# A change to a kernel

A Trainium2 kernel in raw Bass. Each change is traced through the code before it is run; then its result is given, and at the end why.

## The inputs

From the reference program:

~~~python
D_MODEL = 1024
BATCH = 1
SEQ = 512
DEPTH = 1
DEC_BATCH = 8
DEC_SEQ = 4
PAST_LEN = 4096
PAGE_SIZE = 128
D_MIX = D_MODEL
D_MLSTM = D_MIX // 2
MH = 4
DH = D_MLSTM // MH
D_S5 = D_MIX // 4
S5_CH = 16
S5_G = D_S5 // S5_CH
S5_P = 64
D_CONV = D_MIX - D_MLSTM - D_S5
CONV_W = 3
D_FF = ((8 * D_MODEL // 3 + 127) // 128) * 128
CHUNK = 64
EPS = 1e-6
SPLIT_SIZES = (D_MLSTM, D_MLSTM, D_MLSTM, D_MLSTM, MH, MH, D_S5, D_CONV, D_CONV, D_CONV)
PROJ_W = sum(SPLIT_SIZES)
kernel_name = "hymba_style_mlstm_s5_shortconv_macaron"
_drawn_inputs = setup_inputs
def setup_inputs(seed: int = 0) -> dict:
    key = jax.random.key(seed)
    ks = jax.random.split(key, 32)
    f32 = jnp.float32
    nrm = lambda k, shp, s: jax.random.normal(k, shp, f32) * s
    L = DEPTH
    a_im = jnp.broadcast_to(jnp.pi * jnp.arange(S5_P, dtype=f32), (L, S5_G, S5_P))
    fg_base = jnp.broadcast_to(jnp.linspace(3.0, 6.0, MH, dtype=f32), (L, MH))
    return {
        "x_prompt": nrm(ks[0], (BATCH, SEQ, D_MODEL), 1.0),
        "x_sample": nrm(ks[1], (DEC_BATCH, DEC_SEQ, D_MODEL), 1.0),
        "state_mlstm_C": nrm(ks[2], (L, DEC_BATCH, MH, DH, DH), 0.1),
        "state_mlstm_n": nrm(ks[3], (L, DEC_BATCH, MH, DH), 0.1),
        "state_mlstm_m": nrm(ks[4], (L, DEC_BATCH, MH), 0.5),
        "state_s5_re": nrm(ks[5], (L, DEC_BATCH, S5_G, S5_P), 0.5),
        "state_s5_im": nrm(ks[6], (L, DEC_BATCH, S5_G, S5_P), 0.5),
        "state_conv": nrm(ks[7], (L, DEC_BATCH, CONV_W - 1, D_CONV), 1.0),
        "ffn1_w1": nrm(ks[8], (L, D_MODEL, D_FF), D_MODEL ** -0.5),
        "ffn1_w3": nrm(ks[9], (L, D_MODEL, D_FF), D_MODEL ** -0.5),
        "ffn1_w2": nrm(ks[10], (L, D_FF, D_MODEL), D_FF ** -0.5),
        "ffn2_w1": nrm(ks[11], (L, D_MODEL, D_FF), D_MODEL ** -0.5),
        "ffn2_w3": nrm(ks[12], (L, D_MODEL, D_FF), D_MODEL ** -0.5),
        "ffn2_w2": nrm(ks[13], (L, D_FF, D_MODEL), D_FF ** -0.5),
        "norm_g": 1.0 + nrm(ks[14], (L, 6, D_MODEL), 0.02),
        "w_in": nrm(ks[15], (L, D_MODEL, PROJ_W), D_MODEL ** -0.5),
        "ig_bias": nrm(ks[16], (L, MH), 0.1),
        "fg_bias": fg_base + nrm(ks[17], (L, MH), 0.1),
        "s5_a_re": -0.5 + nrm(ks[18], (L, S5_G, S5_P), 0.01),
        "s5_a_im": a_im + nrm(ks[19], (L, S5_G, S5_P), 0.01),
        "s5_log_dt": jax.random.uniform(ks[20], (L, S5_G), f32, math.log(0.001), math.log(0.1)),
        "s5_b_re": nrm(ks[21], (L, S5_G, S5_P, S5_CH), (2 * S5_CH) ** -0.5),
        "s5_b_im": nrm(ks[22], (L, S5_G, S5_P, S5_CH), (2 * S5_CH) ** -0.5),
        "s5_c_re": nrm(ks[23], (L, S5_G, S5_CH, S5_P), (2 * S5_P) ** -0.5),
        "s5_c_im": nrm(ks[24], (L, S5_G, S5_CH, S5_P), (2 * S5_P) ** -0.5),
        "s5_d": nrm(ks[25], (L, D_S5), 1.0),
        "w_glu": nrm(ks[26], (L, D_S5, D_S5), D_S5 ** -0.5),
        "conv_w": nrm(ks[27], (L, CONV_W, D_CONV), CONV_W ** -0.5),
        "mix_g": 1.0 + nrm(ks[28], (L, D_MIX), 0.02),
        "w_out": nrm(ks[29], (L, D_MIX, D_MODEL), D_MIX ** -0.5),
    }
def setup_inputs(seed=0):
    import zlib
    import numpy as np
    out = dict(_drawn_inputs(seed))
    spreads = {}
    factors = {}
    for name, (base, spread) in spreads.items():
        noise = np.random.default_rng([zlib.crc32(name.encode()), seed]).standard_normal(out[name].shape)
        drawn = base * np.exp(spread * noise) if base else spread * noise
        out[name] = __import__('jax').numpy.asarray(drawn.astype(out[name].dtype))
    for name, factor in factors.items():
        out[name] = (out[name] * factor).astype(out[name].dtype)
    return out
~~~

## The kernel

This version passes the check below. Parts that the changes do not touch are left out, as marked.

~~~python
from contextlib import ExitStack
import numpy as np
import concourse.bass as bass
from concourse import mybir
F32 = mybir.dt.float32
F32R = mybir.dt.float32r
I32 = mybir.dt.int32
ALU = mybir.AluOpType
ACT = mybir.ActivationFunctionType
P = 128
D_MODEL, SEQ, DEC_BATCH, DEC_SEQ = 1024, 512, 8, 4
MH, DH, S5_G, S5_P, S5_CH, D_CONV, CONV_W = 4, 128, 16, 64, 16, 256, 3
D_FF = 2816
EPS = 1e-6
TS = DEC_BATCH * DEC_SEQ
T = SEQ + TS
HALF = T // 2
KD = D_MODEL // P
FT = D_FF // P
PARTS = (8, 8, 6)
assert sum(PARTS) == FT
UNIT = KD * P
NT = SEQ // P
NTT = NT + 1
# ... lines 25 to 27 left out
WBLK = [sum(SEQ - P * i for i in range(j)) for j in range(NT + 1)]
WCOL = WBLK[NT] + P
BIG = 3.0e38
MAGIC = 12582912.0
M_GATE, M_U, M_Q, M_K, M_V, M_CG, M_HC, M_BG, M_O, M_END = 0, 1, 3, 7, 11, 15, 17, 19, 21, 25
FFN_UNITS = 2 * FT + KD * len(PARTS)
MIX_BASE = FFN_UNITS
OUT_BASE = MIX_BASE + M_END
FFN2_BASE = OUT_BASE + KD
PRM = {}
# ... lines 38 to 41 left out
    PRM[_n] = (_at, _at + _w)
    _at += _w
NPRM = _at
# ... lines 45 to 49 left out
NCST = _at
NCST2 = MH * P + CH
PI_BELOW = 3.1415925
INV_2PI = 0.15915494309189535
C1, C2, C3 = 6.28125, 0.0019350051879882812, 3.0199159819e-07
LN2_HI, LN2_LO, LOG2E = 0.693359375, -2.12194440e-4, 1.4426950408889634
def build(nc, A):
    with ExitStack() as ctx:
        place = [(nc.sbuf_base + 31) // 32 * 32]
        def sb(name, shape, dt=F32, at=None):
            n = int(np.prod(shape[1:])) * 4
            if at is None:
                at = place[0]
                place[0] += (n + 31) // 32 * 32
            return nc.alloc_sbuf_tensor_at(name, shape, dt, offset=at)
        def sem(name):
            return ctx.enter_context(nc.semaphore(name))
        ps = ctx.enter_context(nc.psum_tensor("ps", [P, 8, 512], F32))
        psf = ps[:].rearrange("p b c -> p (b c)")
        x = sb("x", [P, KD, T])
        xh = sb("xh", [P, KD, T], F32R)
        xl = sb("xl", [P, KD, T], F32R)
# ... lines 72 to 74 left out
        act_t = sb("act_t", [P, 2, T])
# ... lines 76 to 81 left out
        prm = sb("prm", [P, NPRM])
        cst = sb("cst", [P, NCST])
        gpost = sb("gpost", [P, 3, KD])
        stat = sb("stat", [P, 64])
# ... lines 86 to 114 left out
        mbc_at = arena_at + 4 * used[0]
# ... lines 116 to 120 left out
        cols = mix("cols", 60)
# ... lines 122 to 128 left out
        ang = sb("ang", [P, 5, CH], at=arena_at + 4 * hid_end)
        angd = sb("angd", [P, SJ, CH], at=arena_at + 4 * (hid_end + 5 * CH))
# ... lines 131 to 136 stand in the diff
        sn = sb("sn", [P, 2, MH, P], at=y_at + 4 * 2048)
        vw = sb("vw", [P, 2, NT, P + 1], at=y_at + 4 * 3072)
# ... lines 139 to 146 left out
        prm_ = {n: prm[:, a:b] for n, (a, b) in PRM.items()}
        cst_ = {n: cst[:, a:b] for n, (a, b) in CST.items()}
        ident, ones = cst_["ident"], cst_["ones"]
        norm_g = prm_["norm_g"].rearrange("p (n k) -> p n k", n=6)
# ... lines 151 to 153 left out
        h0 = prm_["h0"].rearrange("p (r j b) -> p r j b", r=2, j=SJ)
        conv0 = prm_["conv0"].rearrange("p (c b w) -> p c b w", c=2, w=2)
# ... lines 156 to 161 stand in the diff
        def pair(b):
            return ps[:, b:b + 2, 0:HALF]
# ... lines 164 to 169 left out
        split_done = sem("split_done")
        unit_used = sem("unit_used")
# ... lines 172 to 177 stand in the diff
        h_lo = sem("h_lo")
# ... lines 179 to 181 left out
        xsq_ready = sem("xsq_ready")
        xsq_used = sem("xsq_used")
        x_new = sem("x_new")
        stat_done = sem("stat_done")
        var_ready = sem("var_ready")
# ... lines 187 to 192 stand in the diff
        out_dma = sem("out_dma")
        m_out = sem("m_out")
        dve_chain = sem("dve_chain")
        pool_chain = sem("pool_chain")
        s5_par = sem("s5_par")
# ... lines 198 to 242 left out
        block = ctx.enter_context(nc.Block())
# ... lines 244 to 277 stand in the diff
                if i == 22:
                    spe.wait_ge(hst_ready, SJ)
                    spe.wait_ge(prod_ready, SJ)
                    spe.dma_start(cs[:], A["cT"]).then_inc(cs_in, 16)
                    spe.wait_ge(s5_out, 1)
                    store(A["o_ps5"], s5o[:])
                    store(A["o_ss5"], s5so[:])
                if i == 24:
# ... lines 286 to 293 stand in the diff
            spe.wait_ge(st_evac, MH)
# ... lines 295 to 301 stand in the diff
                store(A["o_yT"][:, kk], x[:, kk])
            spe.wait_ge(m_out, 16)
# ... lines 304 to 318 stand in the diff
                if last:
                    act.wait_ge(y_evac, yb + m + 3)
                    act.wait_ge(ysq_used, qb + m + 1)
                    nc.scalar.activation(act_t[:, s], y[:, m, :], ACT.Square).then_inc(ysq_ready, 1)
            def angles(n):
                for _ in range(n):
                    j = cnt["e"]
                    cnt["e"] += 1
                    act.wait_ge(ang_ready, j + 1)
                    nc.scalar.activation(ei[:, j], angd[:, j], ACT.Sin, scale=2 * PI_BELOW).then_inc(e_sin, 1)
                    nc.scalar.activation(er[:, j], angd[:, j], ACT.Sin, scale=PI_BELOW).then_inc(e_sin, 1)
                    act.wait_ge(e_sin, 3 * j + 2)
                    nc.scalar.activation(er[:, j], er[:, j], ACT.Square).then_inc(e_sin, 1)
            def ffn(f, u0, hb, yb, qb, before):
                prev = before
                for p, n in enumerate(PARTS):
                    last = p == len(PARTS) - 1
# ... lines 336 to 338 left out
                    split(u0, u0 % 2, half(0))
                    prev[0]()
# ... lines 341 to 360 stand in the diff
                            down_evac(2 * i - 2 + c, c, yb, qb, last)
                    prev = [lambda yb=yb, last=last: down_evac(6, 0, yb, qb, last),
                            lambda yb=yb, last=last: down_evac(7, 1, yb, qb, last)]
                    u0 = u1 + KD
# ... lines 365 to 370 stand in the diff
                act.wait_ge(var_ready, n + 1)
                nc.scalar.activation(stat[:, 8:8 + w], stat[:, 0:w], ACT.Sqrt).then_inc(std_ready, 1)
            def square(src, wait):
                n = cnt["sq"]
                cnt["sq"] += 1
                wait()
                if n >= 2:
                    act.wait_ge(xsq_used, n - 1)
                nc.scalar.activation(act_t[:, n % 2], src, ACT.Square).then_inc(xsq_ready, 1)
# ... lines 380 to 386 stand in the diff
                    if n_x is None:
                        square(x[:, kk], lambda: act.wait_ge(x_in[kk // 2], 16))
                    else:
                        square(x[:, kk], lambda: act.wait_ge(x_new, n_x + kk + 1))
# ... lines 391 to 399 stand in the diff
            mix_split(0)
            tail[0]()
# ... lines 402 to 527 left out
                out_sq(m - 2)
# ... lines 529 to 535 stand in the diff
            root()
        @block.vector
        def _(dve):
            V = nc.vector
            chain = [0]
            def link(ins):
                chain[0] += 1
                ins.then_inc(dve_chain, 1)
                dve.wait_ge(dve_chain, chain[0])
            def note(ins):
                chain[0] += 1
# ... lines 547 to 560 stand in the diff
            def down_evac(m, s, yb, qb, u, p, last, banks):
                dve.wait_ge(unit_used, u + 3)
                if p == 0:
                    V.tensor_copy(halves(y[:, m, :]), pair(banks)).then_inc(y_evac, 1)
                else:
                    dve.wait_ge(y_evac, yb + m - KD + 3)
                    V.tensor_tensor(halves(y[:, m, :]), pair(banks), halves(y[:, m, :]), ALU.add).then_inc(y_evac, 1)
                if last:
# ... lines 569 to 575 stand in the diff
                    lo_part(u0, u0 % 2)
                    prev[0]()
# ... lines 578 to 595 stand in the diff
                            m = 2 * i - 2 + c
                            down_evac(m, c, yb, qb, u1 + m, p, last, 2 * c)
                    prev = [lambda yb=yb, p=p, last=last, u1=u1: down_evac(6, 0, yb, qb, u1 + 6, p, last, 0),
                            lambda yb=yb, p=p, last=last, u1=u1: down_evac(7, 1, yb, qb, u1 + 7, p, last, 2)]
                    u0 = u1 + KD
# ... lines 601 to 603 left out
            def scale_col(bank, width):
                n = cnt["norm"]
                cnt["norm"] += 1
                dve.wait_ge(stat_done, n + 1)
                V.tensor_scalar(stat[:, 0:NTT], ps[:, bank, 0:NTT], 1.0 / width, EPS, ALU.mult, ALU.add).then_inc(var_ready, 1)
                dve.wait_ge(std_ready, n + 1)
                V.reciprocal(stat[:, 16:16 + NTT], stat[:, 8:8 + NTT]).then_inc(rcol_ready, 1)
                dve.wait_ge(bc_done, n + 1)
# ... lines 612 to 614 left out
            def scaled(tiles):
                last = None
                for kk, write in tiles:
# ... lines 618 to 625 left out
                    last = (kk, e)
                lo_of(*last)
            def pre_norm(g):
                scale_col(3, D_MODEL)
                bc = psf[:, 6 * 512:6 * 512 + T]
                def write(kk):
# ... lines 632 to 639 stand in the diff
                        note(V.tensor_tensor(y[:, kk], y[:, kk], bc, ALU.mult))
                        done = chain[0]
                    if kk:
                        dve.wait_ge(dve_chain, before)
# ... lines 644 to 657 stand in the diff
                link(V.tensor_scalar(par(S0), src, LOG2E, MAGIC, ALU.mult, ALU.add))
                link(V.tensor_scalar(par(S0), par(S0), -MAGIC, None, ALU.add))
                link(V.tensor_scalar(par(S0), par(S0), -126.0, 127.0, ALU.max, ALU.min))
                link(V.scalar_tensor_tensor(par(S1), par(S0), -LN2_HI, src, ALU.mult, ALU.add))
                link(V.scalar_tensor_tensor(par(S1), par(S0), -LN2_LO, par(S1), ALU.mult, ALU.add))
                link(V.tensor_scalar(par(S2), par(S1), 1.0 / 5040, None, ALU.mult))
                for c in (720, 120, 24, 6, 2, 1):
                    link(V.scalar_tensor_tensor(par(S2), par(S2), 1.0 / c, par(S1), ALU.add, ALU.mult))
                link(V.tensor_scalar(par(S3).bitcast(I32), par(S0), 127.0, 8388608.0, ALU.add, ALU.mult))
                link(V.scalar_tensor_tensor(out, par(S2), 1.0, par(S3), ALU.add, ALU.mult))
            def reduce(out, src, parts):
# ... lines 669 to 705 stand in the diff
                    gate.n += 1
                    ins.then_inc(gv, 1)
# ... lines 708 to 922 left out
            def out_evac(m):
# ... lines 924 to 927 left out
                V.tensor_tensor(acc[:], acc[:], act_t[:, m % 2], ALU.add).then_inc(ysq_used, 1)
            for m in range(2, KD):
                u = OUT_BASE + m
                lo_part(u, u % 2)
# ... lines 932 to 944 stand in the diff
            chain = [0]
            def link(ins):
                chain[0] += 1
                ins.then_inc(pool_chain, 1)
                pool.wait_ge(pool_chain, chain[0])
            def note(ins):
                chain[0] += 1
                ins.then_inc(pool_chain, 1)
            def settle():
                pool.wait_ge(pool_chain, chain[0])
            def signal(s_):
                settle()
                G.memset(stat[:, 61:62], 0.0).then_inc(s_, 1)
            def par(r):
# ... lines 959 to 965 stand in the diff
                turns, whole, rest, small = (ang[:, n] for n in range(4))
# ... lines 967 to 1094 left out
                                     sbc[:, h, DEC_SEQ - 1::DEC_SEQ].unsqueeze(2).to_broadcast([P, DEC_BATCH, P]), ALU.mult))
                signal(cdec_ready)
# ... lines 1097 to 1104 stand in the diff
                    for i, (w, a) in enumerate(((wh, a_hi), (wh, a_lo), (wl, a_hi))):
                        for s in range(2):
# ... lines 1107 to 1125 stand in the diff
                            pe.wait_ge(split_done, u0 + 2 * i + c + 3)
                            pe.wait_ge(y_evac, yb + 2 * i + c + 1)
                            unit((u0 + c) % 2, 2 * c, n, hh, hl,
                                 (lambda kk: pe.wait_ge(h_lo, hb + kk + 1)) if c == 0 else None)
                    u0 += KD
                    hb += n
                    yb += KD
            def token_sums(src, bank, first, last):
                for c in range(NTT):
                    lo = P * c if c < NT else LAST
# ... lines 1136 to 1167 stand in the diff
            def gate_spread():
                pe.wait_ge(gv, 13)
                pe.wait_ge(ga, 8)
                pe.wait_ge(bus_evac, 4)
                for h in range(MH):
                    ins = mm(ps[:, 4 + h, :], sel[0:MH, h * P:(h + 1) * P], row(R_M, 0, SEQ), start=True, stop=True)
# ... lines 1174 to 1258 left out
            for h in range(MH):
# ... lines 1260 to 1270 stand in the diff
            for h in range(MH + 1):
                if h < MH:
# ... lines 1273 to 1280 left out
                    for b in range(DEC_BATCH):
                        c = slice(b * DEC_SEQ, (b + 1) * DEC_SEQ)
                        ins = mm(ps[:, 5, c], cs[:, h, b], qs[:, c], start=(b == 0), stop=False, skip_group_check=True)
                    ins.then_inc(inter_done, 1)
                    pe.wait_ge(st_evac, h)
                    pe.wait_ge(vw_ready, h + 1)
# ... lines 1287 to 1300 stand in the diff
                    own = wgt[0:TS, h, WBLK[NT]:]
                    mm(ps[:, 5, 0:TS], sn[0:TS, 1, h], own[:, P - TS:], start=False, stop=True, skip_group_check=True)
                    for a in range(NT):
                        for jb in range(a + 1):
                            at = WBLK[jb] + P * (a - jb)
                            mm(ps[:, 5, TS + a:TS + a + 1], wgt[:, h, at:at + P], ones, start=False, stop=(jb == a),
                               skip_group_check=True)
                    mm(ps[:, 5, TS + NT:TS + NTT], own, ones[0:TS], start=False, stop=False, skip_group_check=True)
# ... lines 1309 to 1315 stand in the diff
                        mm(ps[:, 7, 0:P + 1], kn[:, h, a], vw[:, h % 2, a], start=(a == 0), stop=(a == NT - 1))
                    mm(ps[:, 7, P + 8:P + 8 + DEC_BATCH], sn[0:TS, 0, h], wkm[0:TS, h], start=True, stop=True)\
                        .then_inc(st_done, 1)
            for m in range(KD):
# ... lines 1320 to 1330 stand in the diff
    return w.reshape(rows, P, cols, P).transpose(2, 1, 0, 3).reshape(cols, P, rows * P)
# ... lines 1332 to 1359 left out
    xs = np.concatenate([np.asarray(i["x_prompt"])[0], np.asarray(i["x_sample"]).reshape(TS, D_MODEL)])
    out["xT"] = _features(xs)
    for f in range(2):
        w1, w3, w2 = (g(f"ffn{f + 1}_{w}") for w in ("w1", "w3", "w2"))
# ... lines 1364 to 1367 left out
    at = np.cumsum([0, dm, dm, dm, dm, MH, MH, 256, 256, 256, 256])
# ... lines 1369 to 1372 left out
    out["win"] = _tiles(np.concatenate([gate, u_, q_, k_, v_, c_, h_, b_, o_], axis=1), KD, M_END)
    order = lambda a: np.concatenate([a[768:1024], a[512:768], a[0:512]])
    out["wout"] = _tiles(order(g("w_out")), KD, KD)
    prm = np.zeros((P, NPRM), np.float32)
# ... lines 1377 to 1408 left out
    A = {n: nc.dram_tensor(n, a.shape, F32, kind="ExternalInput").ap() for n, a in arrays.items()}
    for n, shape in _OUTS.items():
        A[n] = nc.dram_tensor(n, shape, F32, kind="ExternalOutput").ap()
# ... lines 1412 to 1426 left out
~~~

## The check

Each version is built for the chip and then run in the instruction-level simulator with its race detector on. The run must end, and the outputs must be finite and agree with the reference within bounds. A version can fail by a data race, a semaphore race, a deadlock, NaN or inf, wrong values, a read of memory that it has not written, or a refusal by the build. The simulator fills memory that was never written with NaN and refuses most reads of bytes that still belong to an earlier tile.

## Change 1, to the kernel above

~~~diff
--- before.py
+++ after.py
@@ -131,6 +131,7 @@
         cst2 = sb("cst2", [P, NCST2], at=cg_at)
         sel, tpos = cst2[:, 0:MH * P], cst2[:, MH * P:]
         acc = sb("acc", [P, T], at=mbc_at)
+        bcs = sb("bcs", [P, T], at=mbc_at + 4 * T)
         pst = sb("pst", [P, MH, P + 1], at=hs_at)
         rows = sb("rows", [P, 8, T], at=y_at)
         kn = sb("kn", [P, MH, NT, P], at=y_at)
@@ -156,6 +157,7 @@
         n0 = prm_["n0"].rearrange("p (h b) -> p h b", h=MH)
         m0 = prm_["m0"][0:MH, :]
         R_G, R_F, R_E, R_B, R_GM, R_M, R_KEEP, R_BND = range(8)
+        R_IN = 24
         LRE, DT, THETA, MAG, FF, FHI, FLO, IDEN, AR, AI, FRE, FIM, S0, S1, S2, S3, S4, S5 = range(18)
         def halves(t):
             return t.rearrange("p (a c) -> p a c", a=2)
@@ -172,6 +174,8 @@
         xf_ready = sem("xf_ready")
         xh_ready = sem("xh_ready")
         xl_ready = sem("xl_ready")
+        a_ready = sem("a_ready")
+        bc_evac = sem("bc_evac")
         silu_ready = sem("silu_ready")
         h_ready = sem("h_ready")
         h_hi = sem("h_hi")
@@ -187,6 +191,8 @@
         std_ready = sem("std_ready")
         rcol_ready = sem("rcol_ready")
         bc_done = sem("bc_done")
+        gain_in = sem("gain_in")
+        cst_in = sem("cst_in")
         prm_in = sem("prm_in")
         x_in = [sem(f"x_in{i}") for i in range(4)]
         cs_in = sem("cs_in")
@@ -244,34 +250,41 @@
         OUTS_N = [0]
         @block.sync
         def _(spe):
-            spe.dma_start(prm[:], A["prm"]).then_inc(prm_in, 16)
-            for i in range(4):
-                spe.dma_start(x[:, 2 * i:2 * i + 2], A["xT"][:, 2 * i:2 * i + 2]).then_inc(x_in[i], 16)
-            spe.dma_start(cst[:], A["cst"]).then_inc(prm_in, 16)
-            spe.dma_start(cst2[:], A["cst2"]).then_inc(prm_in, 16)
-            def load(u, par, src, half_u, cols=UNIT):
+            def load(u, par, src, cols=UNIT):
                 spe.wait_ge(split_done, u + 1)
                 spe.dma_start(raw[par][:, 0:cols], src).then_inc(raw_full[par], 16)
             def ffn(f, u0):
                 w13, w2 = A[f"w13_{f}"], A[f"w2_{f}"]
                 k0 = 0
                 for n in PARTS:
-                    with spe.Fori(0, n) as i:
+                    first = 1 if f == 0 and k0 == 0 else 0
+                    with spe.Fori(first, n) as i:
                         for c in range(2):
-                            load(u0 + 2 * i + c, (u0 + c) % 2, w13[2 * k0 + 2 * i + c], None)
+                            load(u0 + 2 * i + c, (u0 + c) % 2, w13[2 * k0 + 2 * i + c])
                     u0 += 2 * n
                     with spe.Fori(0, KD // 2) as i:
                         for c in range(2):
-                            load(u0 + 2 * i + c, (u0 + c) % 2, w2[2 * i + c, :, k0 * P:(k0 + n) * P], None, n * P)
+                            load(u0 + 2 * i + c, (u0 + c) % 2, w2[2 * i + c, :, k0 * P:(k0 + n) * P], n * P)
                     u0 += KD
                     k0 += n
             def store(dst, src):
                 spe.dma_start(dst, src).then_inc(out_dma, 16)
                 OUTS_N[0] += 1
+            gains = slice(0, PRM["norm_g"][1])
+            spe.dma_start(prm[:, gains], A["prm"][:, gains]).then_inc(gain_in, 16)
+            spe.dma_start(x[:, 0:2], A["xT"][:, 0:2]).then_inc(x_in[0], 16)
+            load(0, 0, A["w13_0"][0])
+            for i in range(1, 4):
+                spe.dma_start(x[:, 2 * i:2 * i + 2], A["xT"][:, 2 * i:2 * i + 2]).then_inc(x_in[i], 16)
+                if i == 1:
+                    spe.dma_start(cst[:], A["cst"]).then_inc(cst_in, 16)
+            load(1, 1, A["w13_0"][1])
+            spe.dma_start(prm[:, gains.stop:], A["prm"][:, gains.stop:]).then_inc(prm_in, 16)
+            spe.dma_start(cst2[:], A["cst2"]).then_inc(prm_in, 16)
             ffn(0, 0)
             for i in range(M_END):
                 u = MIX_BASE + i
-                load(u, u % 2, A["win"][i], None)
+                load(u, u % 2, A["win"][i])
                 if i == 9:
                     spe.wait_ge(gv, 13)
                     spe.dma_start(A["o_m"], row(R_E, SEQ - 1, T)).then_inc(m_out, 16)
@@ -286,8 +299,8 @@
                     spe.wait_ge(outc_ready, 2)
                     store(A["o_pconv"], zp[:, :, SEQ:SEQ + 2])
                     store(A["o_sconv"], zs[:, :, :, DEC_SEQ:DEC_SEQ + 2])
-            load(OUT_BASE, OUT_BASE % 2, A["wout"][0], None)
-            load(OUT_BASE + 1, (OUT_BASE + 1) % 2, A["wout"][1], None)
+            load(OUT_BASE, OUT_BASE % 2, A["wout"][0])
+            load(OUT_BASE + 1, (OUT_BASE + 1) % 2, A["wout"][1])
             for h in range(MH):
                 spe.wait_ge(cps_used, 2 * h + 2)
                 store(A["o_sC"][:, h], cs[:, h])
@@ -295,7 +308,7 @@
             store(A["o_pC"], pst[:])
             store(A["o_sn"], nst[:])
             for m in range(2, KD):
-                load(OUT_BASE + m, (OUT_BASE + m) % 2, A["wout"][m], None)
+                load(OUT_BASE + m, (OUT_BASE + m) % 2, A["wout"][m])
             ffn(1, FFN2_BASE)
             for kk in range(KD):
                 spe.wait_ge(x_new, 2 * KD + kk + 1)
@@ -304,15 +317,15 @@
             spe.wait_ge(out_dma, 16 * OUTS_N[0])
         @block.scalar
         def _(act):
-            cnt = {"norm": 0, "xs": 0, "ysq": 0, "e": 0, "sq": 0}
+            cnt = {"norm": 0, "xs": 0, "xf": 0, "bc": 0, "e": 0, "sq": 0}
             def split(u, par, half, cols=UNIT):
                 act.wait_ge(raw_full[par], 16 * (half + 1))
                 act.wait_ge(unit_used, u + 1)
                 nc.scalar.copy(wh[par][:, 0:cols], raw[par][:, 0:cols]).then_inc(hi_done, 1)
-            def up_evac(hm, m, s, u_w3, mi):
-                act.wait_ge(unit_used, u_w3 + 3)
-                act.wait_ge(h_ready, hm + 1)
-                nc.scalar.activation(halves(act_t[:, s]), pair(4 * s), ACT.Silu).then_inc(silu_ready, 1)
+            def silu(hm, s):
+                act.wait_ge(a_ready, hm + 1)
+                nc.scalar.activation(act_t[:, s], act_t[:, s], ACT.Silu).then_inc(silu_ready, 1)
+            def hidden_hi(hm, s, mi):
                 act.wait_ge(h_ready, hm + 3)
                 nc.scalar.copy(hh[:, mi, :], dve_t[:, s]).then_inc(h_hi, 1)
             def down_evac(m, s, yb, qb, last):
@@ -341,20 +354,28 @@
                     split(u0 + 1, (u0 + 1) % 2, half(1))
                     prev[1]()
                     split(u0 + 2, u0 % 2, half(2))
+                    if p == 0:
+                        scales_out()
+                    silu(hb, 0)
                     split(u0 + 3, (u0 + 1) % 2, half(3))
-                    up_evac(hb, 0, 0, u0 + 1, 0)
+                    hidden_hi(hb, 0, 0)
                     with act.Fori(1, n // 2) as i:
                         for c in range(4):
                             split(u0 + 4 * i + c, (u0 + c) % 2, (u0 + c) // 2 + 2 * i)
+                            mi, s = 2 * i - 1 + c // 2, (c // 2 + 1) % 2
                             if c % 2:
-                                mi = 2 * i - 1 + c // 2
-                                up_evac(hb + mi, None, (c // 2 + 1) % 2, u0 + 2 * mi + 1, mi)
+                                hidden_hi(hb + mi, s, mi)
+                            else:
+                                silu(hb + mi, s)
                     u1 = u0 + 2 * n
-                    if f == 0:
-                        angles((2, 1, 1)[p])
+                    if f == 0 and p:
+                        angles(2)
                     split(u1, u1 % 2, u1 // 2, n * P)
+                    silu(hb + n - 1, 1)
                     split(u1 + 1, (u1 + 1) % 2, (u1 + 1) // 2, n * P)
-                    up_evac(hb + n - 1, None, 1, u1 - 1, n - 1)
+                    hidden_hi(hb + n - 1, 1, n - 1)
+                    if last:
+                        sqrt_table()
                     with act.Fori(1, KD // 2) as i:
                         for c in range(2):
                             split(u1 + 2 * i + c, (u1 + c) % 2, (u1 + c) // 2 + i, n * P)
@@ -365,6 +386,8 @@
                     hb += n
                     yb += KD
                 return prev
+            def sqrt_table():
+                nc.scalar.activation(stat[0:1, 62:63], stat[0:1, 62:63], ACT.Sqrt)
             def root(w=NTT):
                 n = cnt["norm"]
                 cnt["norm"] += 1
@@ -380,7 +403,8 @@
             def hi_part(kk):
                 e = cnt["xs"]
                 cnt["xs"] += 1
-                act.wait_ge(xf_ready, e + 1)
+                cnt["xf"] += 1
+                act.wait_ge(xf_ready, cnt["xf"])
                 nc.scalar.copy(xh[:, kk], dve_t[:, e % 2]).then_inc(xh_ready, 1)
             def pre_norm(n_x):
                 for kk in range(KD):
@@ -391,9 +415,24 @@
                 root()
                 for kk in range(KD):
                     hi_part(kk)
-            nothing = [lambda: None, lambda: None]
-            pre_norm(None)
-            tail = ffn(0, 0, 0, 0, 0, nothing)
+            def inputs(g, ready):
+                for kk in range(KD):
+                    ready(kk)
+                    nc.scalar.activation(xh[:, kk], x[:, kk], ACT.Copy, scale=norm_g[:, g, kk:kk + 1]).then_inc(xh_ready, 1)
+                    cnt["xs"] += 1
+                    square(x[:, kk], lambda: None)
+                root()
+            def scales_out():
+                cnt["bc"] += 1
+                act.wait_ge(bc_done, cnt["norm"])
+                nc.scalar.copy(bcs[:], psf[:, 6 * 512:6 * 512 + T]).then_inc(bc_evac, 1)
+            def x_loaded(kk):
+                if kk == 0:
+                    act.wait_ge(gain_in, 16)
+                    act.wait_ge(split_done, 2)
+                    sqrt_table()
+                act.wait_ge(x_in[kk // 2], 16)
+            tail = ffn(0, 0, 0, 0, 0, [lambda: None, lambda: inputs(0, x_loaded)])
             def mix_split(i):
                 u = MIX_BASE + i
                 split(u, u % 2, u // 2)
@@ -529,7 +568,7 @@
             def before_ffn2():
                 out_sq(7)
                 root()
-                pre_norm(KD)
+                inputs(4, lambda kk: act.wait_ge(x_new, KD + kk + 1))
             tail = ffn(1, FFN2_BASE, FT, 32, 2 * KD, [lambda: out_sq(6), before_ffn2])
             tail[0]()
             tail[1]()
@@ -547,14 +586,18 @@
                 ins.then_inc(dve_chain, 1)
             def settle():
                 dve.wait_ge(dve_chain, chain[0])
-            cnt = {"norm": 0, "xs": 0, "ysq": 0}
+            cnt = {"norm": 0, "xs": 0, "bc": 0}
             def lo_part(u, par, cols=UNIT):
                 dve.wait_ge(hi_done, u + 1)
                 V.tensor_tensor(wl[par][:, 0:cols], raw[par][:, 0:cols], wh[par][:, 0:cols].bitcast(F32),
                                 ALU.subtract).then_inc(split_done, 1)
-            def up_evac(hm, s, u_w3, mi):
+            def up_first(hm, s, u):
+                dve.wait_ge(unit_used, u + 3)
+                dve.wait_ge(h_ready, hm + 1)
+                V.tensor_tensor(halves(act_t[:, s]), pair(4 * s), halves(bcs[:]), ALU.mult).then_inc(a_ready, 1)
+            def up_second(hm, s, u, mi):
                 dve.wait_ge(silu_ready, hm + 1)
-                dve.wait_ge(unit_used, u_w3 + 3)
+                dve.wait_ge(unit_used, u + 3)
                 V.tensor_tensor(halves(dve_t[:, s]), pair(4 * s + 2), halves(act_t[:, s]), ALU.mult).then_inc(h_ready, 1)
                 dve.wait_ge(h_hi, hm + 1)
                 V.tensor_tensor(hl[:, mi, :], dve_t[:, s], hh[:, mi, :].bitcast(F32), ALU.subtract).then_inc(h_lo, 1)
@@ -569,7 +612,7 @@
                     dve.wait_ge(ysq_ready, qb + m + 1)
                     dve.wait_ge(ysq_used, qb + m + 2)
                     V.tensor_tensor(acc[:], acc[:], act_t[:, s], ALU.add).then_inc(ysq_used, 1)
-            def ffn(f, u0, hb, yb, qb, before):
+            def ffn(f, u0, hb, yb, qb, before, between=lambda p, n: None):
                 prev = before
                 for p, n in enumerate(PARTS):
                     last = p == len(PARTS) - 1
@@ -578,18 +621,29 @@
                     lo_part(u0 + 1, (u0 + 1) % 2)
                     prev[1]()
                     lo_part(u0 + 2, u0 % 2)
+                    if p == 0:
+                        cnt["bc"] += 1
+                        dve.wait_ge(bc_evac, cnt["bc"])
+                    up_first(hb, 0, u0)
+                    between(p, 0)
                     lo_part(u0 + 3, (u0 + 1) % 2)
-                    up_evac(hb, 0, u0 + 1, 0)
+                    up_second(hb, 0, u0 + 1, 0)
+                    between(p, 1)
                     with dve.Fori(1, n // 2) as i:
                         for c in range(4):
                             lo_part(u0 + 4 * i + c, (u0 + c) % 2)
+                            mi, s = 2 * i - 1 + c // 2, (c // 2 + 1) % 2
                             if c % 2:
-                                mi = 2 * i - 1 + c // 2
-                                up_evac(hb + mi, (c // 2 + 1) % 2, u0 + 2 * mi + 1, mi)
+                                up_second(hb + mi, s, u0 + 2 * mi + 1, mi)
+                            else:
+                                up_first(hb + mi, s, u0 + 2 * mi)
                     u1 = u0 + 2 * n
                     lo_part(u1, u1 % 2, n * P)
+                    up_first(hb + n - 1, 1, u1 - 2)
+                    between(p, 2)
                     lo_part(u1 + 1, (u1 + 1) % 2, n * P)
-                    up_evac(hb + n - 1, 1, u1 - 1, n - 1)
+                    up_second(hb + n - 1, 1, u1 - 1, n - 1)
+                    between(p, 3)
                     with dve.Fori(1, KD // 2) as i:
                         for c in range(2):
                             lo_part(u1 + 2 * i + c, (u1 + c) % 2, n * P)
@@ -632,8 +686,37 @@
                     return lambda out: V.scalar_tensor_tensor(out, x[:, kk], norm_g[:, g, kk:kk + 1], bc, ALU.mult,
                                                               ALU.mult).then_inc(xf_ready, 1)
                 scaled([(kk, write(kk)) for kk in range(KD)])
-            def post_norm(g):
-                scale_col(6, D_MODEL)
+            def inputs(g, ready):
+                for kk in range(KD):
+                    ready(kk)
+                    dve.wait_ge(xh_ready, cnt["xs"] + 1)
+                    V.scalar_tensor_tensor(xl[:, kk], x[:, kk], norm_g[:, g, kk:kk + 1], xh[:, kk].bitcast(F32), ALU.mult,
+                                           ALU.subtract).then_inc(xl_ready, 1)
+                    cnt["xs"] += 1
+                token_scale(7, D_MODEL, R_IN)
+            def token_scale(bank, width, at):
+                n = cnt["norm"]
+                cnt["norm"] += 1
+                dve.wait_ge(stat_done, n + 1)
+                V.tensor_scalar(stat[:, 0:NTT], ps[:, bank, 0:NTT], 1.0 / width, EPS, ALU.mult, ALU.add).then_inc(var_ready, 1)
+                dve.wait_ge(std_ready, n + 1)
+                r_in = stat[:, at:at + NTT]
+                V.reciprocal(r_in, stat[:, 8:8 + NTT]).then_inc(rcol_ready, 1)
+                dve.wait_ge(rcol_ready, n + 1)
+                link(V.scalar_tensor_tensor(stat[:, at + 8:at + 8 + NTT], r_in, 1.0 / D_MODEL, r_in, ALU.mult, ALU.mult))
+            def ffn_scale(bank):
+                n = cnt["norm"]
+                cnt["norm"] += 1
+                dve.wait_ge(stat_done, n + 1)
+                link(V.tensor_tensor(stat[:, 0:NTT], ps[:, bank, 0:NTT], stat[:, R_IN + 8:R_IN + 8 + NTT], ALU.mult))
+                V.tensor_scalar(stat[:, 0:NTT], stat[:, 0:NTT], 1.0, EPS, ALU.mult, ALU.add).then_inc(var_ready, 1)
+                dve.wait_ge(std_ready, n + 1)
+                link(V.reciprocal(stat[:, 8:8 + NTT], stat[:, 8:8 + NTT]))
+                V.tensor_tensor(stat[:, 16:16 + NTT], stat[:, 8:8 + NTT], stat[:, R_IN:R_IN + NTT], ALU.mult)\
+                    .then_inc(rcol_ready, 1)
+                dve.wait_ge(bc_done, n + 1)
+            def post_norm(g, scale):
+                scale()
                 bc = psf[:, 4 * 512:4 * 512 + T]
                 for kk in range(KD + 1):
                     if kk < KD:
@@ -644,14 +727,13 @@
                         V.scalar_tensor_tensor(x[:, kk - 1], y[:, kk - 1], gpost[:, g, kk - 1:kk], x[:, kk - 1],
                                                ALU.mult, ALU.add).then_inc(x_new, 1)
                     before = done
-            V.memset(stat[:, 56:57], 0.0).then_inc(split_done, 2)
+            V.memset(stat[:, 62:64], 0.0).then_inc(split_done, 2)
             V.memset(stat[:, 57:58], 0.0).then_inc(unit_used, 2)
             V.memset(stat[:, 58:59], 0.0).then_inc(h_ready, 2)
             V.memset(stat[:, 59:60], 0.0).then_inc(y_evac, 2)
             V.memset(stat[:, 60:61], 0.0).then_inc(ysq_used, 2)
             note(V.memset(acc[:], 0.0))
             note(V.memset(cbd[:], 0.0))
-            note(V.memset(stat[:, 63:64], 0.0))
             def par(r):
                 return s5p[:, r, :]
             def exp_to(out, src):
@@ -669,37 +751,47 @@
                 link(V.scalar_tensor_tensor(out, par(S0), -parts[0], src, ALU.mult, ALU.add))
                 for c in parts[1:]:
                     link(V.scalar_tensor_tensor(out, par(S0), -c, out, ALU.mult, ALU.add))
-            dve.wait_ge(prm_in, 48)
-            settle()
             a_im = prm_["a_im"]
-            link(V.tensor_scalar(par(LRE), prm_["a_re"], -1e-4, None, ALU.min))
-            exp_to(par(DT), prm_["log_dt"])
-            link(V.tensor_tensor(par(THETA), a_im, par(DT), ALU.mult))
-            link(V.tensor_tensor(par(S4), par(LRE), par(DT), ALU.mult))
-            exp_to(par(MAG), par(S4))
-            link(V.tensor_scalar(par(S0), par(THETA), INV_2PI, MAGIC, ALU.mult, ALU.add))
-            link(V.tensor_scalar(par(S0), par(S0), -MAGIC, None, ALU.add))
-            reduce(par(S4), par(THETA), (C1, C2, C3))
-            link(V.tensor_scalar(par(FF), par(S4), INV_2PI, None, ALU.mult))
-            link(V.tensor_scalar(par(S0), par(FF), 4096.0, MAGIC, ALU.mult, ALU.add))
-            link(V.tensor_scalar(par(FHI), par(S0), -MAGIC, 1.0 / 4096, ALU.add, ALU.mult))
-            link(V.tensor_copy(par(S0), par(FHI)))
-            reduce(par(S5), par(S4), (C1, C2, C3))
-            link(V.tensor_scalar(par(FLO), par(S5), INV_2PI, None, ALU.mult))
-            link(V.tensor_tensor(par(S0), par(LRE), par(LRE), ALU.mult))
-            link(V.tensor_tensor(par(S1), a_im, a_im, ALU.mult))
-            link(V.tensor_tensor(par(S0), par(S0), par(S1), ALU.add))
-            link(V.tensor_scalar(gpost[:, 0], norm_g[:, 1], 0.5, None, ALU.mult))
-            link(V.tensor_scalar(gpost[:, 1], norm_g[:, 3], 1.0, None, ALU.mult))
-            link(V.tensor_scalar(gpost[:, 2], norm_g[:, 5], 0.5, None, ALU.mult))
-            V.reciprocal(par(IDEN), par(S0)).then_inc(s5_par, 1)
-            pre_norm(0)
-            tail = ffn(0, 0, 0, 0, 0, [lambda: None, lambda: None])
+            def s5_scalars(p, n):
+                if p:
+                    return
+                if n == 0:
+                    dve.wait_ge(prm_in, 32)
+                    settle()
+                    note(V.tensor_scalar(gpost[:, 0], norm_g[:, 1], 0.5, None, ALU.mult))
+                    note(V.tensor_scalar(gpost[:, 1], norm_g[:, 3], 1.0, None, ALU.mult))
+                    note(V.tensor_scalar(gpost[:, 2], norm_g[:, 5], 0.5, None, ALU.mult))
+                    link(V.tensor_scalar(par(LRE), prm_["a_re"], -1e-4, None, ALU.min))
+                    exp_to(par(DT), prm_["log_dt"])
+                elif n == 1:
+                    link(V.tensor_tensor(par(THETA), a_im, par(DT), ALU.mult))
+                    link(V.tensor_tensor(par(S4), par(LRE), par(DT), ALU.mult))
+                    exp_to(par(MAG), par(S4))
+                elif n == 2:
+                    link(V.tensor_scalar(par(S0), par(THETA), INV_2PI, MAGIC, ALU.mult, ALU.add))
+                    link(V.tensor_scalar(par(S0), par(S0), -MAGIC, None, ALU.add))
+                    reduce(par(S4), par(THETA), (C1, C2, C3))
+                    link(V.tensor_scalar(par(FF), par(S4), INV_2PI, None, ALU.mult))
+                    link(V.tensor_scalar(par(S0), par(FF), 4096.0, MAGIC, ALU.mult, ALU.add))
+                    link(V.tensor_scalar(par(FHI), par(S0), -MAGIC, 1.0 / 4096, ALU.add, ALU.mult))
+                    link(V.tensor_copy(par(S0), par(FHI)))
+                    reduce(par(S5), par(S4), (C1, C2, C3))
+                    link(V.tensor_scalar(par(FLO), par(S5), INV_2PI, None, ALU.mult))
+                else:
+                    link(V.tensor_tensor(par(S0), par(LRE), par(LRE), ALU.mult))
+                    link(V.tensor_tensor(par(S1), a_im, a_im, ALU.mult))
+                    link(V.tensor_tensor(par(S0), par(S0), par(S1), ALU.add))
+                    V.reciprocal(par(IDEN), par(S0)).then_inc(s5_par, 1)
+            def x_loaded(kk):
+                if kk == 0:
+                    dve.wait_ge(gain_in, 16)
+                dve.wait_ge(x_in[kk // 2], 16)
+            tail = ffn(0, 0, 0, 0, 0, [lambda: None, lambda: inputs(0, x_loaded)], s5_scalars)
             lo_part(MIX_BASE, MIX_BASE % 2)
             tail[0]()
             lo_part(MIX_BASE + 1, (MIX_BASE + 1) % 2)
             tail[1]()
-            post_norm(0)
+            post_norm(0, lambda: ffn_scale(6))
             pre_norm(2)
             def gate(s):
                 def step(ins):
@@ -932,13 +1024,13 @@
                 out_evac(m - 2)
             def before_ffn2():
                 out_evac(7)
-                post_norm(1)
-                link(V.memset(acc[:], 0.0))
-                pre_norm(4)
+                post_norm(1, lambda: scale_col(6, D_MODEL))
+                note(V.memset(acc[:], 0.0))
+                inputs(4, lambda kk: None)
             tail = ffn(1, FFN2_BASE, FT, 32, 2 * KD, [lambda: out_evac(6), before_ffn2])
             tail[0]()
             tail[1]()
-            post_norm(2)
+            post_norm(2, lambda: ffn_scale(6))
         @block.gpsimd
         def _(pool):
             G = nc.gpsimd
@@ -959,7 +1051,7 @@
                 return s5p[:, r, :]
             def madd(out, src, a, b):
                 return G.tensor_scalar(out, src, a, b, ALU.mult, ALU.add)
-            pool.wait_ge(prm_in, 48)
+            pool.wait_ge(prm_in, 32)
             pool.wait_ge(s5_par, 1)
             tp = tpos
             for j in range(SJ):
@@ -1097,8 +1189,8 @@
         @block.tensor
         def _(pe):
             mm = nc.tensor.matmul
-            cnt = {"norm": 0, "sq": 0, "post": 0}
-            def unit(par, bank, n, a_hi, a_lo, wait_k=None):
+            cnt = {"norm": 0, "sq": 0, "post": 0, "bc": 0}
+            def unit(par, bank, n, a_hi, a_lo, wait_k=None, after_k=None):
                 for kk in range(n):
                     if wait_k:
                         wait_k(kk)
@@ -1107,19 +1199,31 @@
                             last = mm(ps[:, bank + s, 0:HALF], w[par][:, kk * P:(kk + 1) * P],
                                       a[:, kk, s * HALF:(s + 1) * HALF], start=(kk == 0 and i == 0),
                                       stop=(kk == n - 1 and i == 2))
+                    if after_k and kk < n - 1:
+                        after_k(kk)
                 last.then_inc(unit_used, 1)
+                if after_k:
+                    after_k(n - 1)
             def ffn(u0, hb, yb, e0):
+                def up(u, h, c, wait_k=None, after_k=None):
+                    pe.wait_ge(split_done, u + c + 3)
+                    if c % 2 == 0:
+                        pe.wait_ge(h_ready, h + c // 2 + 1)
+                    unit((u0 + c) % 2, 2 * c, KD, xh, xl, wait_k, after_k)
                 for p, n in enumerate(PARTS):
-                    with pe.Fori(0, n // 2) as i:
+                    if p == 0:
+                        up(u0, hb, 0, lambda kk: pe.wait_ge(xl_ready, e0 + kk + 1), lambda kk: squares(kk, KD, 7))
+                        up(u0, hb, 1)
+                        spread(R_IN, 6, 7, 0)
+                        up(u0, hb, 2)
+                        cnt["bc"] += 1
+                        pe.wait_ge(bc_evac, cnt["bc"])
+                        up(u0, hb, 3)
+                    with pe.Fori(1 if p == 0 else 0, n // 2) as i:
                         for c in range(4):
-                            par, s = (u0 + c) % 2, c // 2
-                            pe.wait_ge(split_done, u0 + 4 * i + c + 3)
-                            if c % 2 == 0:
-                                pe.wait_ge(h_ready, hb + 2 * i + s + 1)
-                            if s == 0 and p:
+                            if c < 2 and p:
                                 pe.wait_ge(y_evac, yb + 1 + c)
-                            first = p == 0 and c == 0
-                            unit(par, 2 * c, KD, xh, xl, (lambda kk: pe.wait_ge(xl_ready, e0 + kk + 1)) if first else None)
+                            up(u0 + 4 * i, hb + 2 * i, c)
                     u0 += 2 * n
                     with pe.Fori(0, KD // 2) as i:
                         for c in range(2):
@@ -1136,32 +1240,32 @@
                     ins = mm(ps[:, bank, c:c + 1], src[:, lo:lo + P], ones, start=(first and c == 0), stop=last,
                              skip_group_check=True)
                 return ins
-            def squares(n, bank):
-                for i in range(n):
-                    pe.wait_ge(xsq_ready, cnt["sq"] + 1)
-                    ins = token_sums(act_t[:, cnt["sq"] % 2], bank, i == 0, i == n - 1)
-                    cnt["sq"] += 1
-                    ins.then_inc(xsq_used, 1)
-                mm(ps[:, bank, NTT:NTT + 1], ident, ones, start=False, stop=True, skip_group_check=True).then_inc(stat_done, 1)
-            def spread(bank, bank_s, col_s):
+            def squares(i, n, bank):
+                pe.wait_ge(xsq_ready, cnt["sq"] + 1)
+                token_sums(act_t[:, cnt["sq"] % 2], bank, i == 0, i == n - 1).then_inc(xsq_used, 1)
+                cnt["sq"] += 1
+                if i == n - 1:
+                    mm(ps[:, bank, NTT:NTT + 1], ident, ones, start=False, stop=True, skip_group_check=True)\
+                        .then_inc(stat_done, 1)
+            def spread(col, bank, bank_s, col_s):
                 n = cnt["norm"]
                 cnt["norm"] += 1
                 pe.wait_ge(rcol_ready, n + 1)
                 for c in range(NTT):
                     w = P if c < NT else TS
                     out = ps[:, bank, P * c:P * c + P] if c < NT else ps[:, bank_s, col_s:col_s + TS]
-                    ins = mm(out, stat[:, 16 + c:17 + c].to_broadcast([P, P]), ident[:, P - w:P], start=True, stop=True)
+                    ins = mm(out, stat[:, col + c:col + 1 + c].to_broadcast([P, P]), ident[:, P - w:P], start=True, stop=True)
                 ins.then_inc(bc_done, 1)
             def pre_norm():
-                squares(KD, 3)
-                spread(6, 7, 0)
+                for kk in range(KD):
+                    squares(kk, KD, 3)
+                spread(16, 6, 7, 0)
             def post_norm():
                 cnt["post"] += KD
                 pe.wait_ge(ysq_used, cnt["post"] + 2)
                 token_sums(acc, 6, True, True).then_inc(stat_done, 1)
-                spread(4, 5, 0)
-            pe.wait_ge(prm_in, 48)
-            pre_norm()
+                spread(16, 4, 5, 0)
+            pe.wait_ge(cst_in, 16)
             ffn(0, 0, 0, 0)
             post_norm()
             pre_norm()
@@ -1260,11 +1364,13 @@
                 ins = nc.tensor.transpose(ps[0:TS, 7, h * P:(h + 1) * P], v[:, h, SEQ:], ident)
             ins.then_inc(nat_done, 1)
             pe.wait_ge(nat_evac, 2 * MH + 2)
-            squares(2, 6)
-            spread(3, 6, 8)
-            pe.wait_ge(xf_ready, 2 * KD + 2)
-            squares(2, 6)
-            spread(3, 6, 8)
+            for c in range(2):
+                squares(c, 2, 6)
+            spread(16, 3, 6, 8)
+            pe.wait_ge(xf_ready, KD + 2)
+            for c in range(2):
+                squares(c, 2, 6)
+            spread(16, 3, 6, 8)
             pe.wait_ge(t_evac, M_END)
             pe.wait_ge(glu_sig, 2)
             pe.wait_ge(cs_in, 16)
@@ -1287,14 +1393,14 @@
                     mm(ps[:, 7, :], sn[0:TS, 0, h], vbig[0:TS, 0:4].rearrange("p b d -> p (b d)"), start=True, stop=True)\
                         .then_inc(cps_done, 1)
                 if h:
-                    pe.wait_ge(xf_ready, 2 * KD + 4 + h - 1)
-                    squares(1, 6)
+                    pe.wait_ge(xf_ready, KD + 4 + h - 1)
+                    squares(0, 1, 6)
                 if h < MH:
                     pe.wait_ge(cps_used, 2 * h + 1)
                     mm(ps[:, 7, :], sn[0:TS, 0, h], vbig[0:TS, 4:8].rearrange("p b d -> p (b d)"), start=True, stop=True)\
                         .then_inc(cps_done, 1)
                     pe.wait_ge(p_ready, h + 1)
-                    pe.wait_ge(xf_ready, 2 * KD + 4 + max(h - 1, 0))
+                    pe.wait_ge(xf_ready, KD + 4 + max(h - 1, 0))
                     for jb in range(NT):
                         mm(ps[:, 3 + h % 2, P * jb:], vn[:, h, jb], wgt[:, h, WBLK[jb]:WBLK[jb + 1]], start=(jb == 0),
                            stop=(jb == NT - 1), skip_group_check=True)
@@ -1309,7 +1415,7 @@
                     mm(ps[:, 5, TS + NT:TS + NTT], prodn[:], ones, start=False, stop=True, skip_group_check=True)\
                         .then_inc(num_done, 1)
                 if h:
-                    spread(3 + (h - 1) % 2, 6, 8)
+                    spread(16, 3 + (h - 1) % 2, 6, 8)
                 if h < MH:
                     pe.wait_ge(cps_used, 2 * h + 2)
                     for a in range(NT):
@@ -1320,11 +1426,10 @@
                 u = OUT_BASE + m
                 pe.wait_ge(split_done, u + 3)
                 if m == 0:
-                    pe.wait_ge(xf_ready, 3 * KD)
+                    pe.wait_ge(xf_ready, 2 * KD)
                 pe.wait_ge(y_evac, 24 + m + 1)
                 unit(u % 2, 2 * (m % 2), KD, xh, xl, (lambda kk: pe.wait_ge(xl_ready, 2 * KD + kk + 1)) if m == 0 else None)
             post_norm()
-            pre_norm()
             ffn(FFN2_BASE, FT, 32, 3 * KD)
             post_norm()
 def _tiles(w, rows, cols):
~~~

### Trace

1. The diff in order. `bcs` [P,T] is placed at `mbc_at + 4*T`, and `R_IN = 24` names stat columns. New semaphores are `a_ready`, `bc_evac`, `gain_in`, `cst_in`. SP splits `prm` in two, loads units 0 and 1 by hand, and starts the first `Fori` at 1. ACT splits `up_evac` into `silu` and `hidden_hi`, and adds `scales_out`, `sqrt_table`, `inputs`, an `xf` count, and angles 2+2. DVE gains `up_first`/`up_second`, `inputs`, `token_scale`, `ffn_scale`, and `s5_scalars` spread through `ffn`. Pool waits `prm_in` 32. PE peels the first four units, puts squares in bank 7, gives `spread` a column argument, and lowers its `xf_ready` constants by KD.

2. Loads. `load(0,…)` waits `split_done` 1 and `load(1,…)` waits 2; the DVE memset gives 2 at once. `Fori(1, 8)` continues at units 2, 3, up to 15, and later parts start at 0. Each `raw_full` count stays one per load. `prm_in` now has two DMAs, hence 32. The `cst` load is counted only on `cst_in`, which PE waits for. Can Pool touch `cst` early? Pool waits `s5_par`, which DVE raises in `between(0, 3)`, after `unit_used` waits on PE matmuls that follow `cst_in`. That order is transitive. The `gains` slice starts at 0 and ends after `norm_g`; ACT and DVE both wait `gain_in` before using it.

3. First inputs. ACT does split 0, split 1, then per kk writes `xh[:,kk]` and a square. DVE waits `xh_ready` kk+1 and writes `xl`. PE waits `xl_ready`, runs the matmuls in banks 0 and 1, then `squares(kk)`. Can the square ring stall? Square n waits `xsq_used >= n-1`: n=2 needs 1, given after kk=0; n=7 needs 6, given after kk=5. None waits for a later item. All three write paths are legal: ACT and DVE write F32R tiles in SBUF, and the scale is a [P,1] pointer.

4. Bank 7 then holds columns 0 to 5. DVE reads 0 to 4 after `stat_done`, while PE goes on to banks 2 and 3. `spread(R_IN, 6, 7, 0)` waits `rcol_ready`, raised after that read, and fills bank 6 plus 32 columns of bank 7. Repeated `start=True` clears bits, not data, as the Trainium skill's PSUM page says. PE then writes banks 4 and 5 while ACT copies banks 6 and 7 to `bcs`. Unit 3, which writes 6 and 7, first waits `bc_evac`. No shared bank is left unordered.

5. Does the peeled start deadlock? ACT split 2 needs unit 0, then `bc_done`. PE needs units 0 and 1, whose lo parts precede `inputs` on DVE, plus `rcol_ready`. DVE lo 2 needs only ACT split 2, then `bc_evac`, then `up_first`. ACT `silu` gets `a_ready`; split 3 needs unit 1. PE unit 2 needs `split_done` 5, unit 3 needs 6, and both arrive. `prm_in` 32 in `between(0, 0)` waits on two DMAs issued without later dependencies. The chain moves.

6. Loop, p=0, i=1. c=0: DVE lo 4, then `up_first(1, 1, 2)` waits `unit_used` 5 (unit 2) and `h_ready` 2, reading banks 4 and 5. c=1: `up_second(1,1,3,1)` waits unit 3, banks 6 and 7. c=2: `up_first(2,0,4)`, banks 0 and 1; PE unit 4 waited `h_ready` 3, reached by `up_second(0)`. Last trip i=3: mi 5 and 6; the tail handles mi 7 with u = 14. For n=6 the tail handles 5 with u1-2. ACT has matching mi and s. The `act_t[s]` write in `up_first(hm)` waits `h_ready >= hm+1`, so `up_second(hm-2)` has read it.

7. Were waits lost in `hidden_hi`? Formerly ACT waited `unit_used`, protecting `hh` against the previous part's down matmuls. Now `h_ready >= hm+3` comes from DVE, which itself waited for the new unit, later than those matmuls on PE. MATMULs complete in program order by the TensorE page. `up_first` on `act_t` after the squares also follows `stat_done`.

8. The arithmetic. First branch is a·r, second branch is unscaled, so the down result is y/r. `ffn_scale` forms sum·r²/1024 + EPS, square root, reciprocal, times r. This equals the true post-norm multiplier. The last tile uses the same partitions (96 to 127 for samples) in `token_sums` and `spread`, so r lines up. The middle post-norm keeps `scale_col`, as it should.

9. Stat hazards. `r_in` occupies 24 to 28 and r²/D occupies 32 to 36; both are consumed in `post_norm(0)` or `post_norm(2)`, and the mixer lies between. Same-engine reads are closed: `token_scale` waits on `rcol_ready` and links, `ffn_scale` links before its reads. The missing step between the link and `tensor_scalar` is none. `sqrt_table` reads column 62, written by the memset that raises `split_done` to 2, waited by ACT. Its second call follows ACT waits on later handshakes.

10. Second FFN. ACT `inputs(4)` waits `x_new` 8+kk+1; DVE gets the same order through `xh_ready`. PE waits `xl_ready` 24+kk+1; 8+8+8 were given before. Banks 0 to 3 were evacuated, since `post_norm` waits `ysq_used`. Is the noted acc memset ordered before the adds? The link in `token_scale` waits for a chain count that includes it.

11. Counts. `xf_ready` loses the first eight: KD+2, KD+4, 2*KD agree. `xh` and `xl` totals keep them, so `xs` parity holds. The norm count is raised once per root, scale and spread everywhere. ACT `scales_out` waits `bc_done >= cnt["norm"]`, 1 the first time. Angles are 2+1+1 before and 2+2 now; `s5_par` comes in part 0, ahead of the first angles wait.

12. s5 values. The chunks keep program order and S4 survives from `reduce` to `reduce`. `gpost` notes are covered by the next link. None stands inside a `Fori`, so the Python counter is exact.

13. Space of `bcs`. It overlays the arena beside `acc`. The extents of `mbc`, the neighbours and `ang`/`angd` are left out, so an overlap cannot be shown. Any other direct `xf_ready` wait in omitted lines is equally unseen.

14. Forecast. The riskiest new access is PE unit 3 overwriting banks 6 and 7 under the ACT copy; `pe.wait_ge(bc_evac, cnt["bc"])` closes it. No printed line gives a fault, so a pass is expected, with the placement of `bcs` as the remaining doubt.

Verdict before the run: it passes the check (chance of passing: 77 in 100).

### Result

The version passed the check.

## Why change 1 passed

A near version failed with a data race:

~~~text
RaceCondition: Single-core race (core 0)
READ(stat_66) without proper synchronization with prior op WRITE(stat_66) which is DVE instruction #8, but this READ is only synchronized with DVE instructions through #2.
Prior Instruction I-1843 : DVE Memset out=[dt.float32@stat_66_set+62:[[64, 128], [1, 2]]] mode=Const constant=0  update:S[dve_chain]++1
Current Instruction I-585 : ACT Activation wait:S[gain_in]>=16 out=[dt.float32@stat_66_set+62:[[64, 1], [1, 1]]] in=[dt.float32@stat_66_set+62:[[64, 1], [1, 1]], 0, 1, 0] func=ActivationFunctionType.Sqrt 
~~~

From that version to this one (the hunks that bear on the fault; 6 others are left out):

~~~diff
--- before.py
+++ after.py
@@ -429,4 +430,5 @@
                 if kk == 0:
                     act.wait_ge(gain_in, 16)
+                    act.wait_ge(split_done, 2)
                     sqrt_table()
                 act.wait_ge(x_in[kk // 2], 16)
@@ -726,5 +728,5 @@
                                                ALU.mult, ALU.add).then_inc(x_new, 1)
                     before = done
-            V.memset(stat[:, 56:57], 0.0).then_inc(split_done, 2)
+            V.memset(stat[:, 62:64], 0.0).then_inc(split_done, 2)
             V.memset(stat[:, 57:58], 0.0).then_inc(unit_used, 2)
             V.memset(stat[:, 58:59], 0.0).then_inc(h_ready, 2)
@@ -733,5 +735,4 @@
             note(V.memset(acc[:], 0.0))
             note(V.memset(cbd[:], 0.0))
-            note(V.memset(stat[:, 62:64], 0.0))
             def par(r):
                 return s5p[:, r, :]
~~~

The easiest place to break is the new dummy activation `sqrt_table()`, which runs on ACT after splits 0 and 1 and reads `stat[0:1, 62:63]`. In this version DVE's first instruction, `V.memset(stat[:, 62:64], 0.0).then_inc(split_done, 2)`, writes that column, and `x_loaded` has `act.wait_ge(split_done, 2)` directly before the first call. Only DVE adds to `split_done` in the printed code, and its first increment is this one, so a value of 2 means that the column is written. The later call on ACT comes behind this wait too.

The near version cleared columns 62 and 63 in a later memset that raised only `dve_chain`, and ACT waited directly before the call for `gain_in` alone; its last DVE order came from the `unit_used` wait of split 1. Counting the printed memsets, five carry start increments, then come `acc` and `cbd`, so the clearing one is the eighth, which fits the message: prior write "DVE instruction #8", ACT synchronised "through #2", the memset that raises `unit_used`. The message names the pair, I-1843 and I-585, with the Sqrt waiting on `S[gain_in]>=16`. The completion of the `gain_in` DMA says nothing about this DVE memset, since SP issues that DMA before any wait.

The rule comes from the message: a read must be synchronised with the write that produced its bytes. The Trainium skill's architecture page agrees that engines run in parallel and are ordered only by semaphores. The simulator pass does not settle the chip; no chip run is shown.

The trace in hindsight. The forecast was right. Step 9 decided it: column 62 is "written by the memset that raises `split_done` to 2, waited by ACT", exactly the order that the near version lacked. Step 14 instead ranked the PE overwrite of banks 6 and 7 as riskiest; its closing line, the `bc_evac` wait, is in the code. Step 13 rested on left-out lines, and step 8's alignment of the samples on partitions 96 to 127 uses the unprinted `LAST`. The pass settles, for the simulator, the doubts about the placement of `bcs` and about unseen `xf_ready` waits.

To carry over. When a change adds a dummy instruction on one engine just to warm a table, check who initialises its operand and that a wait before it covers that write, for example through an increment attached to that very write or a later one of that engine; a wait on a DMA issued before any wait, like the one on `gain_in` here, orders nothing about it.
